# A change to a kernel

A Trainium2 kernel in Tile. Each change is traced through the code before it is run; then its result is given, and at the end why.

## The inputs

From the reference program:

~~~python
D_MODEL = 2048
BATCH = 1
SEQ = 256
DEPTH = 1
D_A = D_MODEL // 2
D_B = D_MODEL // 2
D_C = D_MODEL // 2
GROUP = 128
N_GROUPS_B = D_B // GROUP
CHUNK = 128
CONV_A = 3
CONV_C = 31
N_BRANCH = 3
D_FF = -(-8 * D_MODEL // (3 * 256)) * 256
LN_EPS = 1e-5
DEEPNORM_ALPHA = (2 * DEPTH) ** 0.25
DEEPNORM_BETA = (8 * DEPTH) ** -0.25
D_IN = 3 * D_A + 2 * D_B + 2 * D_C + N_BRANCH * D_MODEL
SPLITS = (D_A, 2 * D_A, 3 * D_A, 3 * D_A + D_B, 3 * D_A + 2 * D_B,
          3 * D_A + 2 * D_B + D_C, 3 * D_A + 2 * D_B + 2 * D_C)
kernel_name = "hybrid_gated_conv_sgu_conformer_deepnorm"
_first_inputs = setup_inputs
_narrow_inputs = setup_inputs
~~~

The reference program's inputs, by name, type and shape:

~~~text
x: float32 [1, 256, 2048]
ln_in_g: float32 [2048]
ln_in_b: float32 [2048]
w_in: float32 [1, 2048, 13312]
gate_bias: float32 [1, 6144]
conv_a_w: float32 [1, 3, 1024]
sg_ln_g: float32 [1, 1024]
sg_ln_b: float32 [1, 1024]
sg_w: float32 [1, 8, 128, 128]
sg_b: float32 [1, 8, 128]
cc_conv_w: float32 [1, 31, 1024]
cc_conv_b: float32 [1, 1024]
cc_ln_g: float32 [1, 1024]
cc_ln_b: float32 [1, 1024]
w_branch: float32 [1, 3, 1024, 2048]
w_out: float32 [1, 2048, 2048]
ln_mix_g: float32 [1, 2048]
ln_mix_b: float32 [1, 2048]
w_ffn_in: float32 [1, 2048, 11264]
w_ffn_out: float32 [1, 5632, 2048]
ln_ffn_g: float32 [1, 2048]
ln_ffn_b: float32 [1, 2048]
~~~

## The kernel

This version passes the check below.

~~~python
from contextlib import ExitStack
import concourse.bass as bass
import concourse.tile as tile
from concourse import bass_utils, mybir
from concourse.masks import make_identity
from concourse._compat import with_exitstack
F32 = mybir.dt.float32
F32R = mybir.dt.float32r
BF16 = mybir.dt.bfloat16
AF = mybir.ActivationFunctionType
ALU = mybir.AluOpType
P = 128
D = 2048
S = 256
NT = S // P
DA = D // 2
KC = 31
KA = 3
DFF = 5632
EPS = 1e-5
ALPHA = 2.0 ** 0.25
NW = 512
KT = 2
RAW_BUFS = 5
SPLIT_BUFS = 7
DMA_AHEAD = 6
SPLIT_AHEAD = 3
DEFER = 2
BACKGROUND = 2
WARM = 16
SKEW = 5
ACT_BLOCKS = (3, 2)
SKEW_IN = 4
SKEW_OUT = 6
FF_PARTS = ((0, 4), (4, 8), (8, 11))
S_PAIRS = 3
H_PAIRS = 2
SUMS_AT = 5
X_PAIRS = 2
LEAD = 6
OFF_AB, OFF_AC, OFF_AH = 0, DA, 2 * DA
OFF_BU, OFF_BV = 3 * DA, 4 * DA
OFF_CA, OFF_CG = 5 * DA, 6 * DA
OFF_G = 7 * DA
@with_exitstack
def trunk_kernel(ctx: ExitStack, tc: tile.TileContext, x, ln_in_g, ln_in_b, w_in, gate_bias,
                 conv_a_w, sg_ln_g, sg_ln_b, sg_w, sg_b, cc_conv_w, cc_conv_b, cc_ln_g, cc_ln_b,
                 w_branch, w_out, ln_mix_g, ln_mix_b, w_ffn_in, w_ffn_out, ln_ffn_g, ln_ffn_b, out):
    nc = tc.nc
    PSUM = bass.MemoryType.PSUM
    const = ctx.enter_context(tc.tile_pool(name="const", bufs=1))
    wp = ctx.enter_context(tc.tile_pool(name="wp", bufs=SPLIT_BUFS))
    act = ctx.enter_context(tc.tile_pool(name="act", bufs=1))
    tmp = ctx.enter_context(tc.tile_pool(name="tmp", bufs=8))
    small = ctx.enter_context(tc.tile_pool(name="small", bufs=4))
    small.tile([P, 32], F32, name="align", bufs=1)
    halves = [ctx.enter_context(tc.tile_pool(name=f"ps_half{i}", bufs=4, space=PSUM)) for i in range(2)]
    def acc_bank():
        return halves[0].tile([P, NW], F32, name="acc")
    def tp_bank():
        return blocks(halves[1].tile([P, NW], F32, name="acc"))
    x2d = x.rearrange("b s d -> (b s) d")
    out2d = out.rearrange("b s d -> (b s) d")
    def cols(j, w=NW):
        return slice(j * w, (j + 1) * w)
    def new_tmp():
        return tmp.tile([P, NW], F32, name="tmp")
    def blocks(ap):
        return ap.rearrange("p (b d) -> p b d", d=P)
    plan = []
    chunk = {}
    def add_chunk(key, src, n0, kt0, nk):
        chunk[key] = (len(plan), nk)
        for k in range(0, nk, KT):
            r0 = (kt0 + k) * P
            plan.append(src[r0:r0 + KT * P, n0:n0 + NW].rearrange("(k p) n -> p k n", p=P))
    block = {}
    fast = set()
    def add_block(key, src, n0, kt0, nk, pairs=0):
        rest = nk - 2 * pairs
        lead = min(LEAD, rest)
        steps, k = [("one", 2 * pairs + q) for q in range(lead)], 2 * pairs + lead
        for i in range(pairs):
            steps.append(("pair", i))
            upto = 2 * pairs + lead + (rest - lead) * (i + 1) // pairs
            steps.extend(("one", q) for q in range(k, upto))
            k = upto
        steps.extend(("one", q) for q in range(k, nk))
        block[key] = []
        for kind, q in steps:
            ks = (q,) if kind == "one" else (2 * q, 2 * q + 1)
            block[key].append((kind, q, len(plan)))
            if kind == "pair":
                fast.add(len(plan))
            for kk in ks:
                r0 = (kt0 + kk) * P
                plan.append(src[r0:r0 + P, n0:n0 + 2 * NW].rearrange("p (n c) -> p n c", c=NW))
    raw_t, split_t = {}, {}
    state = {"dma": 0, "split": 0}
    background = []
    def split_tile(t, n=KT):
        hi = wp.tile([P, KT, NW], F32R, name="whi")[:, 0:n, :]
        nc.scalar.copy(out=hi, in_=t)
        lo = wp.tile([P, KT, NW], F32R, name="wlo")[:, 0:n, :]
        nc.vector.tensor_tensor(out=lo, in0=t, in1=hi.bitcast(F32), op=ALU.subtract)
        return hi, lo
    def split_pair(t0, t1):
        b12, b11, b22, b21 = t0[:, 0, :], t0[:, 1, :], t1[:, 0, :], t1[:, 1, :]
        ts = wp.tile([P, 3, NW], F32, name="tsum", bufs=1)
        def add(out, a, b):
            nc.vector.tensor_tensor(out=out, in0=a, in1=b, op=ALU.add)
        add(ts[:, 0, :], b11, b12)
        add(b12, b12, b22)
        add(ts[:, 1, :], ts[:, 0, :], b22)
        second = split_tile(t1)
        add(ts[:, 2, :], ts[:, 1, :], b21)
        low = split_tile(ts[:, 0:2, :])
        first = split_tile(t0)
        last = split_tile(ts[:, 2:3, :], 1)
        def part(pair, i):
            return pair[0][:, i, :], pair[1][:, i, :]
        return {"b11": part(first, 1), "t3": part(first, 0), "b22": part(second, 0), "b21": part(second, 1),
                "t1": part(low, 0), "t2": part(low, 1), "t4": part(last, 0)}
    def split_one():
        j = state["split"]
        if j in fast:
            split_t[j] = split_pair(raw_t.pop(j), raw_t.pop(j + 1))
            state["split"] += 2
            return
        t = raw_t.pop(j)
        split_t[j] = split_tile(t)
        state["split"] += 1
    def load_one():
        j = state["dma"]
        t = wp.tile([P, KT, NW], F32, name="wraw", bufs=RAW_BUFS)
        nc.sync.dma_start(out=t, in_=plan[j])
        raw_t[j] = t
        state["dma"] += 1
    def may_split():
        j = state["split"]
        return j in raw_t and (j not in fast or j + 1 in raw_t)
    def pump(i):
        while state["dma"] < min(len(plan), i + 1 + DMA_AHEAD):
            while state["dma"] - state["split"] >= RAW_BUFS:
                split_one()
            load_one()
        while state["split"] < min(len(plan), i + 1 + SPLIT_AHEAD) and may_split():
            split_one()
        for _ in range(min(BACKGROUND, len(background))):
            background.pop(0)()
    def mm_tile(ps, xh, xl, t, k, hi, lo, kk, first, last):
        ts = cols(t, P)
        nc.tensor.matmul(ps, lhsT=xh[:, k, ts], rhs=hi[:, kk, :], start=first, stop=False)
        nc.tensor.matmul(ps, lhsT=xh[:, k, ts], rhs=lo[:, kk, :], start=False, stop=False)
        nc.tensor.matmul(ps, lhsT=xl[:, k, ts], rhs=hi[:, kk, :], start=False, stop=last)
    deferred = []
    clock = [0]
    def defer(fn, after=DEFER, banks=True):
        deferred.append((clock[0] + after, fn, banks))
    def run_deferred(held=False):
        due = [d for d in deferred if d[0] <= clock[0] and not (held and d[2])]
        deferred[:] = [d for d in deferred if d not in due]
        for d in due:
            d[1]()
    def gemm(key, xs, evac, skew=0):
        first_tile, nk = chunk[key]
        xh, xl = xs
        ps = [acc_bank() for _ in range(NT)]
        n = nk // KT
        for i in range(n + skew):
            if i < n:
                pump(first_tile + i)
            for t, ii in ((0, i), (1, i - skew)):
                if not 0 <= ii < n:
                    continue
                hi, lo = split_t[first_tile + ii]
                for kk in range(KT):
                    k = ii * KT + kk
                    mm_tile(ps[t], xh, xl, t, k, hi, lo, kk, k == 0, k == nk - 1)
                if ii == n - 1:
                    if t == NT - 1:
                        halves.reverse()
                    evac(t, ps[t])
            clock[0] += 1
            run_deferred()
        for i in range(n):
            split_t.pop(first_tile + i)
    def product(ps, a, b, first, last):
        (ah, al), (bh, bl) = a, b
        nc.tensor.matmul(ps, lhsT=ah, rhs=bh, start=first, stop=False)
        nc.tensor.matmul(ps, lhsT=ah, rhs=bl, start=False, stop=False)
        nc.tensor.matmul(ps, lhsT=al, rhs=bh, start=False, stop=last)
    def gemm_block(key, xs, evac, combos=None, with_sums=None):
        steps = block[key]
        xh, xl = xs
        pairs = sum(kind == "pair" for kind, _, _ in steps)
        outs = {at: acc_bank() for at in ((0, 0), (1, 0), (0, 1), (1, 1))}
        adds, shared, free_at = {}, None, 0
        def a_of(k, t):
            return xh[:, k, cols(t, P)], xl[:, k, cols(t, P)]
        def c_of(i, c):
            return combos[0][:, c, i, :], combos[1][:, c, i, :]
        for s_, (kind, q, tile_) in enumerate(steps):
            pump(tile_)
            b = split_t.pop(tile_)
            first, last = s_ == 0, s_ == len(steps) - 1
            if kind == "one":
                hi, lo = b
                for i, ((t, n), ps) in enumerate(outs.items()):
                    product(ps, a_of(q, t), (hi[:, n, :], lo[:, n, :]), first, last)
                    if last:
                        evac(i, t, n, ps, adds.get((t, n)))
            else:
                if q == 0:
                    shared = [halves[1].tile([P, NW], F32, name="acc") for _ in range(4)]
                p1, p5, p6, p7 = shared
                st, sp = q == 0, q == pairs - 1
                product(outs[0, 1], a_of(2 * q + 1, 0), b["b21"], first, last)
                product(outs[0, 0], c_of(q, 3), b["b22"], first, last)
                product(p5, c_of(q, 0), b["t1"], st, sp)
                product(p6, c_of(q, 1), b["t2"], st, sp)
                product(p1, a_of(2 * q, 0), b["b11"], st, sp)
                product(p7, c_of(q, 2), b["t3"], st, sp)
                product(outs[1, 1], a_of(2 * q + 1, 1), b["t4"], first, last)
                if sp:
                    c1, u, r, v, w = (new_tmp() for _ in range(5))
                    nc.scalar.copy(out=c1, in_=p1)
                    nc.vector.tensor_tensor(out=u, in0=p6, in1=c1, op=ALU.add)
                    nc.vector.tensor_tensor(out=r, in0=p5, in1=u, op=ALU.subtract)
                    nc.vector.tensor_tensor(out=v, in0=u, in1=p7, op=ALU.subtract)
                    nc.vector.tensor_tensor(out=w, in0=p7, in1=r, op=ALU.add)
                    adds = {(0, 1): c1, (1, 1): v, (0, 0): r, (1, 0): w}
                    free_at = s_ + 3
                    if with_sums is not None:
                        with_sums()
            clock[0] += 1 if kind == "one" else 2
            run_deferred(shared is not None and not 0 < free_at <= s_ and not last)
        halves.reverse()
    def transpose4(src):
        tp = tp_bank()
        for b in range(4):
            nc.tensor.transpose(out=tp[:, b, :], in_=src[:, b, :], identity=ident)
        return tp
    def split_to(dst, b0, t, src):
        h = dst[0][:, b0:b0 + 4, cols(t, P)]
        nc.scalar.copy(out=h, in_=src)
        nc.vector.tensor_tensor(out=dst[1][:, b0:b0 + 4, cols(t, P)], in0=src, in1=h.bitcast(F32),
                                op=ALU.subtract)
    def mean_rstd(stats, mv=None, rs=None):
        if mv is None:
            mv = small.tile([P, 2], F32, name="mv")
        nc.vector.bn_aggr(out=mv, in_=stats)
        if rs is None:
            rs = small.tile([P, 1], F32, name="rstd")
        nc.vector.tensor_scalar(out=mv[:, 1:2], in0=mv[:, 1:2], scalar1=EPS, scalar2=None, op0=ALU.add)
        nc.gpsimd.tensor_tensor(out=rs, in0=mv[:, 1:2], in1=mhalf, op=ALU.pow)
        return mv[:, 0:1], rs
    def stats_tile(name, n):
        return [small.tile([P, n, 6], F32, name=f"{name}{t}", bufs=1) for t in range(NT)]
    wi = w_in[0]
    BR_A, BR_B, BR_C = 0, 1, 2
    def plan_in(nm, off, j):
        add_chunk((nm, j), wi, off + j * NW, 0, 16)
    def plan_branch(n):
        for b in range(2):
            add_block(("g", n, b), wi, OFF_G + n * D + 2 * b * NW, 0, 16, X_PAIRS)
            add_block(("p", n, b), w_branch[0, n], 2 * b * NW, 0, 8)
    for j in range(2):
        plan_in("cg", OFF_CG, j)
        plan_in("ca", OFF_CA, j)
    for nm, off in (("bv", OFF_BV), ("bu", OFF_BU)):
        for j in range(2):
            plan_in(nm, off, j)
    plan_branch(BR_B)
    for nm, off in (("ac", OFF_AC), ("ah", OFF_AH), ("ab", OFF_AB)):
        add_block(nm, wi, off, 0, 16, X_PAIRS)
    plan_branch(BR_A)
    plan_branch(BR_C)
    add_block(("o", 0), w_out[0], 0, 0, 16, X_PAIRS)
    for j in (2, 3):
        add_chunk(("o", j), w_out[0], j * NW, 0, 16)
    for f0, f1 in FF_PARTS:
        for f in range(f0, f1, 2):
            if f + 1 == f1:
                add_chunk(("fg", f), w_ffn_in[0], f * NW, 0, 16)
                add_chunk(("fu", f), w_ffn_in[0], DFF + f * NW, 0, 16)
                continue
            if f == 0:
                add_chunk(("fg", 0), w_ffn_in[0], 0, 0, 16)
                add_chunk(("fg", 1), w_ffn_in[0], NW, 0, 16)
            else:
                add_block(("fg", f), w_ffn_in[0], f * NW, 0, 16, S_PAIRS)
            add_block(("fu", f), w_ffn_in[0], DFF + f * NW, 0, 16, S_PAIRS)
        nk = (f1 - f0) * 4
        add_block(("fo", f0, 0), w_ffn_out[0], 0, f0 * 4, nk, H_PAIRS)
        if f1 * NW < DFF:
            add_block(("fo", f0, 1), w_ffn_out[0], 2 * NW, f0 * 4, nk, H_PAIRS)
        else:
            for j in (2, 3):
                add_chunk(("fo", f0, j), w_ffn_out[0], j * NW, f0 * 4, nk)
    cwx = ExitStack()
    cwp = cwx.enter_context(tc.tile_pool(name="cwp", bufs=1))
    cw = cwp.tile([P, 8, KC + KA], F32, name="cw")
    xin = ExitStack()
    xpool = xin.enter_context(tc.tile_pool(name="xpool", bufs=1))
    xt = [xpool.tile([P, D], F32, name=f"x{t}") for t in range(NT)]
    def load_x(t):
        for c0, c1 in ((0, 2 * NW), (2 * NW, 3 * NW), (3 * NW, 4 * NW)):
            nc.sync.dma_start(out=xt[t][:, c0:c1], in_=x2d[cols(t, P), c0:c1])
    load_x(0)
    load_one()
    load_x(1)
    load_one()
    ln_rows = xpool.tile([32, P], F32, name="ln_rows")
    rows = xpool.tile([64, P], F32, name="rows")
    cwrows = xpool.tile([KC + KA, DA], F32, name="cwrows")
    sgw = xpool.tile([P, 8, P], F32, name="sgw")
    for r0, src in ((0, ln_in_g), (16, ln_in_b)):
        nc.scalar.dma_start(out=ln_rows[r0:r0 + 16, :], in_=src.rearrange("(r p) -> r p", p=P))
    ident = const.tile([P, P], F32, name="ident")
    make_identity(nc, ident)
    mhalf = const.tile([P, 1], F32, name="mhalf")
    nc.vector.memset(mhalf, -0.5)
    warm = const.tile([P, 1], F32, name="warm")
    nc.scalar.activation(out=warm, in_=mhalf, func=AF.Sigmoid)
    mv_in = [const.tile([P, 2], F32, name=f"mvin{t}") for t in range(NT)]
    rs_in = [const.tile([P, 1], F32, name=f"rsin{t}") for t in range(NT)]
    prm = const.tile([P, 96], F32, name="prm")
    PR_ING, PR_INB, PR_MG, PR_MB, PR_SGB, PR_CB, PR_CLG, PR_CLB = 0, 16, 32, 48, 64, 72, 80, 88
    def pcol(base, b):
        return prm[:, base + b:base + b + 1]
    zero = xpool.tile([P, NW], BF16, name="zero")
    nc.vector.memset(zero, 0.0)
    wps = acc_bank()
    for i in range(WARM):
        nc.tensor.matmul(wps, lhsT=zero[:, 0:P], rhs=zero, start=i == 0, stop=i == WARM - 1)
    tp = tp_bank()
    nc.tensor.transpose(out=tp[:, 0, 0:32], in_=ln_rows, identity=ident[0:32, 0:32])
    nc.scalar.copy(out=prm[:, 0:32], in_=tp[:, 0, 0:32])
    def norm_transposed(dst, q, t, src, mu, rs, pg, pb, out_xhat, act=2, y=None):
        nc.vector.tensor_scalar(out=out_xhat, in0=src, scalar1=mu, scalar2=rs,
                                op0=ALU.subtract, op1=ALU.mult)
        tp = transpose4(blocks(out_xhat))
        y = blocks(new_tmp()) if y is None else y
        for b in range(4):
            g, bb = pcol(pg, 4 * q + b), pcol(pb, 4 * q + b)
            if b < act:
                nc.scalar.activation(out=y[:, b, :], in_=tp[:, b, :], func=AF.Identity, scale=g, bias=bb)
            else:
                nc.vector.tensor_scalar(out=y[:, b, :], in0=tp[:, b, :], scalar1=g, scalar2=bb,
                                        op0=ALU.mult, op1=ALU.add)
        split_to(dst, 4 * q, t, y)
    def new_xt(pool):
        return (pool.tile([P, 16, S], F32R, name="th"), pool.tile([P, 16, S], F32R, name="tl"))
    def token_sums(dst, q, y0, y1, n):
        a11, a12, a21, a22 = y0[:, 0:2 * n:2, :], y0[:, 1:2 * n:2, :], y1[:, 0:2 * n:2, :], y1[:, 1:2 * n:2, :]
        xa, xb = (new_tmp().rearrange("p (c b d) -> p c b d", c=2, d=P)[:, :, 0:n, :] for _ in range(2))
        x1, x2, x3, x4 = xa[:, 0], xa[:, 1], xb[:, 0], xb[:, 1]
        for o, p_, q_, op in ((x1, a21, a22, ALU.subtract), (x2, x1, a11, ALU.subtract),
                              (x3, a21, a11, ALU.subtract), (x4, a12, x2, ALU.add)):
            nc.vector.tensor_tensor(out=o, in0=p_, in1=q_, op=op)
        for c, o in ((0, xa), (2, xb)):
            h = dst[0][:, c:c + 2, q:q + n, :]
            nc.scalar.copy(out=h, in_=o)
            nc.vector.tensor_tensor(out=dst[1][:, c:c + 2, q:q + n, :], in0=o, in1=h.bitcast(F32), op=ALU.subtract)
    xT = new_xt(act)
    def new_sums():
        return tuple(act.tile([P, 4, H_PAIRS, P], F32R, name=f"sum{i}") for i in range(2))
    xTS = new_sums()
    x_kept = [blocks(xpool.tile([P, NW], F32, name=f"xk{t}")) for t in range(NT)]
    def x_stats(t):
        st = xpool.tile([P, 4, 6], F32, name=f"st{t}")
        for q in range(4):
            nc.vector.bn_stats(out=st[:, q, :], in_=xt[t][:, cols(q)])
        return mean_rstd(st, mv_in[t], rs_in[t])
    def x_norm(t, q):
        mu, rs = x_ms[t]
        norm_transposed(xT, q, t, xt[t][:, cols(q)], mu, rs, PR_ING, PR_INB, new_tmp(), act=ACT_BLOCKS[t],
                        y=x_kept[t] if q == 0 else None)
    x_ms = [x_stats(0)]
    x_norm(0, 0)
    split_one()
    x_norm(0, 1)
    split_one()
    x_norm(0, 2)
    x_ms.append(x_stats(1))
    for t, q in ((1, 0), (0, 3), (1, 1), (1, 2), (1, 3)):
        x_norm(t, q)
    for r0, n, src in ((PR_MG, 16, ln_mix_g[0]), (PR_MB, 16, ln_mix_b[0]), (PR_CB, 8, cc_conv_b[0]),
                       (PR_CLG, 8, cc_ln_g[0]), (PR_CLB, 8, cc_ln_b[0])):
        nc.sync.dma_start(out=rows[r0 - 32:r0 - 32 + n, :], in_=src.rearrange("(r p) -> r p", p=P))
    nc.sync.dma_start(out=rows[PR_SGB - 32:PR_SGB - 24, :], in_=sg_b[0])
    nc.sync.dma_start(out=cwrows[0:KC, :], in_=cc_conv_w[0])
    nc.sync.dma_start(out=cwrows[KC:KC + KA, :], in_=conv_a_w[0])
    nc.sync.dma_start(out=sgw, in_=sg_w[0].rearrange("g t s -> t g s"))
    br = ExitStack()
    brp = None
    cc_tok, cc_stats = [], stats_tile("cst", 2)
    b_ln, wT = [], []
    def more_params():
        nonlocal brp
        tp = tp_bank()
        nc.tensor.transpose(out=tp[:, 0, 0:64], in_=rows, identity=ident[0:64, 0:64])
        nc.vector.tensor_copy(out=prm[:, 32:96], in_=tp[:, 0, 0:64])
        for b0 in range(0, 8, 2):
            tp = tp_bank()
            for b in range(2):
                nc.tensor.transpose(out=tp[:, b, 0:KC + KA], in_=cwrows[:, cols(b0 + b, P)],
                                    identity=ident[0:KC + KA, 0:KC + KA])
            nc.vector.tensor_copy(out=cw[:, b0:b0 + 2, :], in_=tp[:, 0:2, 0:KC + KA])
        nc.gpsimd.affine_select(out=sgw, in_=sgw, pattern=[[0, 8], [-1, P]], base=0, channel_multiplier=1,
                                compare_op=ALU.is_ge, fill=0.0)
        tps = [transpose4(sgw[:, b0:b0 + 4, :]) for b0 in range(0, 8, 4)]
        xin.close()
        brp = br.enter_context(tc.tile_pool(name="brp", bufs=1))
        wT.append(blocks(brp.tile([P, D], F32, name="merged0")[:, 0:DA]))
        for i, tp in enumerate(tps):
            nc.scalar.copy(out=wT[0][:, 4 * i:4 * i + 4, :], in_=tp)
        for src in (sg_ln_g, sg_ln_b):
            t_ = brp.tile([P, DA], F32, name="tok", bufs=2)
            nc.scalar.dma_start(out=t_, in_=src[0:1].broadcast_to([P, DA]))
            b_ln.append(t_)
    defer(lambda: token_sums(xTS, 0, x_kept[0], x_kept[1], X_PAIRS), SUMS_AT, False)
    defer(more_params, SUMS_AT + 1)
    def branch_c_chunk(j):
        sig, st = {}, {}
        def evac_cg(t, ps):
            sig[t] = new_tmp()
            nc.scalar.activation(out=sig[t], in_=ps, func=AF.Sigmoid)
        gemm(("cg", j), xT, evac_cg, skew=SKEW_IN if j == 0 else 0)
        def evac_ca(t, ps):
            y = new_tmp()
            nc.vector.tensor_tensor(out=y, in0=ps, in1=sig[t], op=ALU.mult)
            def later():
                if t == 0:
                    st["pad"] = brp.tile([P, 4, KC + 1 + S], F32, name="pad", bufs=2)
                    nc.vector.memset(st["pad"][:, :, 0:KC - 1], 0.0)
                tp = transpose4(blocks(y))
                nc.scalar.copy(out=st["pad"][:, :, KC - 1 + t * P:KC - 1 + (t + 1) * P], in_=tp)
                if t == NT - 1:
                    queue_conv(st["pad"])
            defer(later)
        def queue_conv(pad):
            def tap(q, b):
                if q == 0 and b == 0:
                    st["cv"] = brp.tile([P, 4, S], F32, name="cv", bufs=2)
                cv, w_ = st["cv"], cw[:, 4 * j + b, q:q + 1]
                if q == 0:
                    nc.vector.tensor_scalar(out=cv[:, b, :], in0=pad[:, b, 0:S], scalar1=w_,
                                            scalar2=pcol(PR_CB, 4 * j + b), op0=ALU.mult, op1=ALU.add)
                else:
                    nc.vector.scalar_tensor_tensor(out=cv[:, b, :], in0=pad[:, b, q:q + S], scalar=w_,
                                                   in1=cv[:, b, :], op0=ALU.mult, op1=ALU.add)
            def back():
                if not cc_tok:
                    cc_tok.extend(brp.tile([P, DA], F32, name="tok", bufs=2) for _ in range(NT))
                for t in range(NT):
                    tp = transpose4(st["cv"][:, :, cols(t, P)])
                    dst = cc_tok[t][:, cols(j)]
                    nc.scalar.copy(out=blocks(dst), in_=tp)
                    nc.vector.bn_stats(out=cc_stats[t][:, j, :], in_=dst)
            for q in range(KC):
                for b in range(4):
                    background.append(lambda q=q, b=b: tap(q, b))
            background.append(lambda: defer(back))
        gemm(("ca", j), xT, evac_ca)
    for j in range(2):
        branch_c_chunk(j)
    def finish_c(y):
        for t in range(NT):
            mu, rs = mean_rstd(cc_stats[t])
            nc.vector.tensor_scalar(out=cc_tok[t], in0=cc_tok[t], scalar1=mu, scalar2=rs,
                                    op0=ALU.subtract, op1=ALU.mult)
        for b0 in range(0, 8, 2):
            tp = tp_bank().rearrange("p (b t) d -> p b (t d)", b=2)
            for b in range(2):
                for t in range(NT):
                    nc.tensor.transpose(out=tp[:, b, cols(t, P)], in_=cc_tok[t][:, cols(b0 + b, P)],
                                        identity=ident)
            z, sg = new_tmp().rearrange("p (b s) -> p b s", b=2), new_tmp().rearrange("p (b s) -> p b s", b=2)
            for b in range(2):
                nc.vector.tensor_scalar(out=z[:, b, :], in0=tp[:, b, :], scalar1=pcol(PR_CLG, b0 + b),
                                        scalar2=pcol(PR_CLB, b0 + b), op0=ALU.mult, op1=ALU.add)
            nc.scalar.activation(out=sg, in_=z, func=AF.Sigmoid)
            nc.vector.tensor_tensor(out=z, in0=z, in1=sg, op=ALU.mult)
            h = y[0][:, b0:b0 + 2, :]
            nc.scalar.copy(out=h, in_=z)
            nc.vector.tensor_tensor(out=y[1][:, b0:b0 + 2, :], in0=z, in1=h.bitcast(F32), op=ALU.subtract)
    def new_y():
        return (brp.tile([P, 8, S], F32R, name="yh"), brp.tile([P, 8, S], F32R, name="yl"))
    vt = {(t, j): brp.tile([P, NW], F32, name="gate", bufs=4) for t in range(NT) for j in range(2)}
    bst_ = brp.tile([P, 64], F32, name="bst")
    bst = [bst_[:, 12 * t:12 * t + 12].rearrange("p (j s) -> p j s", s=6) for t in range(NT)]
    for j in range(2):
        def evac_bv(t, ps, j=j):
            nc.scalar.copy(out=vt[t, j], in_=ps)
            nc.vector.bn_stats(out=bst[t][:, j, :], in_=vt[t, j])
        gemm(("bv", j), xT, evac_bv)
    def norm_v(t, j, mu, rs):
        v = vt[t, j]
        return [lambda: nc.vector.scalar_tensor_tensor(out=v, in0=v, scalar=mu, in1=b_ln[0][:, cols(j)],
                                                       op0=ALU.subtract, op1=ALU.mult),
                lambda: nc.vector.scalar_tensor_tensor(out=v, in0=v, scalar=rs, in1=b_ln[1][:, cols(j)],
                                                       op0=ALU.mult, op1=ALU.add)]
    b_ms = [mean_rstd(bst[t]) for t in range(NT)]
    background[:0] = [f for j in range(2) for t in range(NT) for f in norm_v(t, j, *b_ms[t])]
    yb = new_y()
    for j in range(2):
        def evac_bu(t, ps, j=j):
            u = new_tmp()
            nc.scalar.copy(out=u, in_=ps)
            def later():
                mx = tp_bank()
                for b in range(4):
                    nc.tensor.matmul(mx[:, b, :], lhsT=wT[0][:, 4 * j + b, :], rhs=vt[t, j][:, cols(b, P)],
                                     start=True, stop=True)
                for b in range(4):
                    nc.vector.scalar_tensor_tensor(out=u[:, cols(b, P)], in0=mx[:, b, :],
                                                   scalar=pcol(PR_SGB, 4 * j + b), in1=u[:, cols(b, P)],
                                                   op0=ALU.add, op1=ALU.mult)
                defer(lambda: split_to(yb, 4 * j, t, transpose4(blocks(u))), 3)
            defer(later, 3 + t)
        gemm(("bu", j), xT, evac_bu)
    merged = [brp.tile([P, D], F32, name=f"merged{t}") for t in range(NT)]
    def total(ps, add):
        if add is None:
            return ps
        c = new_tmp()
        nc.vector.tensor_tensor(out=c, in0=ps, in1=add, op=ALU.add)
        return c
    def to_left(dst, sums, k, t, a, after):
        def go():
            tp = transpose4(blocks(a))
            if k > 0:
                split_to(dst, 4 * k, t, tp)
                return
            y = kept[t] = blocks(new_tmp())
            nc.scalar.copy(out=y, in_=tp)
            split_to(dst, 0, t, y)
            if t == NT - 1:
                defer(lambda: token_sums(sums, 0, kept[0], kept[1], H_PAIRS), 1, False)
        defer(go, after)
    kept = {}
    def branch(n, y, first, mT=None):
        for b in range(2):
            gates = {}
            gb = []
            def load_bias(o=n * D + 2 * b * NW):
                for i in range(2):
                    gb.append(new_tmp())
                    nc.gpsimd.dma_start(out=gb[i], in_=gate_bias[0:1, o + i * NW:o + (i + 1) * NW].broadcast_to([P, NW]))
            def evac_g(i, t, h, ps, add):
                g = gates[t, h] = brp.tile([P, NW], F32, name="gate", bufs=4)
                nc.vector.tensor_tensor(out=g, in0=total(ps, add), in1=gb[h], op=ALU.add)
                nc.scalar.activation(out=g, in_=g, func=AF.Sigmoid)
            gemm_block(("g", n, b), xT, evac_g, xTS, load_bias)
            if b == 1 and mT is not None:
                mT.extend(new_xt(act))
                mTS.extend(new_sums())
                later = late[:]
                late.clear()
                for i, f in enumerate(later):
                    f(DEFER + i)
            def evac_p(i, t, h, ps, add):
                j = 2 * b + h
                m = merged[t][:, cols(j)]
                z = gates[t, h]
                if first:
                    nc.vector.tensor_tensor(out=m, in0=ps, in1=z, op=ALU.mult)
                else:
                    nc.vector.tensor_tensor(out=z, in0=ps, in1=z, op=ALU.mult)
                    nc.vector.tensor_tensor(out=m, in0=m, in1=z, op=ALU.add)
                if mT is not None:
                    def move(after):
                        to_left(mT, mTS, j, t, m, after)
                    if b == 0:
                        late.append(move)
                    else:
                        move(DEFER + 1 + i)
            gemm_block(("p", n, b), y(), evac_p)
    late, mTS = [], []
    branch(BR_B, lambda: yb, True)
    ya = new_y()
    ac, pads, cvs = {}, {}, {}
    def evac_ac(i, t, h, ps, add):
        a = ac[t, h] = brp.tile([P, NW], F32, name="gate", bufs=4)
        if add is None:
            nc.scalar.copy(out=a, in_=ps)
        else:
            nc.vector.tensor_tensor(out=a, in0=ps, in1=add, op=ALU.add)
    gemm_block("ac", xT, evac_ac, xTS)
    def evac_ah(i, t, h, ps, add):
        u = ac[t, h]
        nc.vector.tensor_tensor(out=u, in0=total(ps, add), in1=u, op=ALU.mult)
        def later():
            if h not in pads:
                pads[h] = brp.tile([P, 4, KC + 1 + S], F32, name="pad", bufs=2)
                nc.vector.memset(pads[h][:, :, 0:KA - 1], 0.0)
            pad = pads[h]
            tp = transpose4(blocks(u))
            nc.scalar.copy(out=pad[:, :, KA - 1 + t * P:KA - 1 + (t + 1) * P], in_=tp)
            if t < NT - 1:
                return
            cv = cvs[h] = brp.tile([P, 4, S], F32, name="cv", bufs=2)
            for q in range(KA):
                for b in range(4):
                    w_ = cw[:, 4 * h + b, KC + q:KC + q + 1]
                    if q == 0:
                        nc.vector.tensor_scalar(out=cv[:, b, :], in0=pad[:, b, 0:S], scalar1=w_,
                                                scalar2=None, op0=ALU.mult)
                    else:
                        nc.vector.scalar_tensor_tensor(out=cv[:, b, :], in0=pad[:, b, q:q + S], scalar=w_,
                                                       in1=cv[:, b, :], op0=ALU.mult, op1=ALU.add)
        defer(later, DEFER + i)
    gemm_block("ah", xT, evac_ah, xTS)
    def evac_ab(i, t, h, ps, add):
        a = total(ps, add)
        if add is None:
            a = new_tmp()
            nc.scalar.copy(out=a, in_=ps)
        def later():
            tp = transpose4(blocks(a))
            z = blocks(a)
            nc.vector.tensor_tensor(out=z, in0=tp, in1=cvs[h][:, :, cols(t, P)], op=ALU.mult)
            split_to(ya, 4 * h, t, z)
        defer(later, DEFER + i)
    gemm_block("ab", xT, evac_ab, xTS)
    branch(BR_A, lambda: ya, False)
    while background:
        background.pop(0)()
    yc, mT = [], []
    def prepare_c():
        yc.extend(new_y())
        finish_c(yc)
    defer(prepare_c, 3)
    branch(BR_C, lambda: yc, False, mT)
    ffp = None
    R, x2T, xS = [], [], []
    def open_ffn():
        nonlocal ffp
        br.close()
        cwx.close()
        ffp = ctx.enter_context(tc.tile_pool(name="ffp", bufs=1))
        ffp.tile([P, 16], F32, name="align")
        x2T.extend(new_xt(ffp))
        R.extend(ffp.tile([P, D], F32, name=f"R{t}") for t in range(NT))
        xS.extend(ffp.tile([P, 4, S_PAIRS, P], F32R, name=f"xS{i}") for i in range(2))
    defer(open_ffn, 1)
    def bcast(src, j):
        t_ = new_tmp()
        nc.gpsimd.dma_start(out=t_, in_=src[0:1, cols(j)].broadcast_to([P, NW]))
        return t_
    stm = stats_tile("stm", 4)
    lg2, lb2 = (a.rearrange("(o d) -> o d", o=1) for a in (ln_in_g, ln_in_b))
    def residual_rows(j):
        for t in range(NT):
            nc.gpsimd.dma_start(out=R[t][:, cols(j)], in_=x2d[cols(t, P), cols(j)])
    def residual(j, wait):
        gj, bj = bcast(lg2, j), bcast(lb2, j)
        def go():
            for t in range(NT):
                xr = R[t][:, cols(j)]
                nc.vector.scalar_tensor_tensor(out=xr, in0=xr, scalar=mv_in[t][:, 0:1], in1=gj,
                                               op0=ALU.subtract, op1=ALU.mult)
                nc.vector.scalar_tensor_tensor(out=xr, in0=xr, scalar=rs_in[t], in1=bj,
                                               op0=ALU.mult, op1=ALU.add)
        defer(go, wait, False)
    def evac_o(t, j, ps, add=None):
        dst = R[t][:, cols(j)]
        nc.vector.scalar_tensor_tensor(out=dst, in0=dst, scalar=ALPHA, in1=total(ps, add),
                                       op0=ALU.mult, op1=ALU.add)
        nc.vector.bn_stats(out=stm[t][:, j, :], in_=dst)
        if j < 3:
            return
        mu, rs = mean_rstd(stm[t])
        for q in range(4):
            r_ = R[t][:, cols(q)]
            y = None
            if 2 * q < S_PAIRS:
                y = kept[t, q] = blocks(ffp.tile([P, NW], F32, name="a", bufs=4))
            norm_transposed(x2T, q, t, r_, mu, rs, PR_MG, PR_MB, r_, y=y)
        if t == NT - 1:
            for q in range((S_PAIRS + 1) // 2):
                defer(lambda q=q: token_sums(xS, 2 * q, kept[0, q], kept[1, q], min(2, S_PAIRS - 2 * q)), 6 + q, False)
    for j, at in enumerate((2, 4, 8, 10)):
        defer(lambda j=j: residual_rows(j), at, False)
    for j, at in enumerate((5, 7, 15, 17)):
        defer(lambda j=j: residual(j, 4), at, False)
    gemm_block(("o", 0), mT, lambda i, t, h, ps, add: evac_o(t, h, ps, add), mTS)
    for j in (2, 3):
        gemm(("o", j), mT, lambda t, ps, j=j: evac_o(t, j, ps), skew=SKEW if j == 3 else 0)
    def mix_residual(j):
        gj, bj = bcast(ln_mix_g, j), bcast(ln_mix_b, j)
        def go():
            for t in range(NT):
                cs = R[t][:, cols(j)]
                nc.vector.scalar_tensor_tensor(out=cs, in0=cs, scalar=ALPHA, in1=gj, op0=ALU.mult, op1=ALU.mult)
                nc.vector.scalar_tensor_tensor(out=cs, in0=bj, scalar=ALPHA, in1=cs, op0=ALU.mult, op1=ALU.add)
        defer(go, 3, False)
    stf = stats_tile("stm", 4)
    f_ln = {}
    def silu(ps, add=None):
        c = total(ps, add)
        a = ffp.tile([P, NW], F32, name="a", bufs=4)
        nc.scalar.activation(out=a, in_=c, func=AF.Sigmoid)
        nc.vector.tensor_tensor(out=a, in0=c, in1=a, op=ALU.mult)
        return a
    def gated(a, ps, add=None):
        nc.vector.tensor_tensor(out=a, in0=total(ps, add), in1=a, op=ALU.mult)
    def add_out(t, j, ps):
        r_ = R[t][:, cols(j)]
        nc.vector.tensor_tensor(out=r_, in0=r_, in1=ps, op=ALU.add)
        if not last_part:
            return
        nc.vector.bn_stats(out=stf[t][:, j, :], in_=r_)
        if j < 3:
            return
        mu, rs = mean_rstd(stf[t])
        for q in range(4):
            r_ = R[t][:, cols(q)]
            nc.vector.scalar_tensor_tensor(out=r_, in0=r_, scalar=mu, in1=f_ln[0, q],
                                           op0=ALU.subtract, op1=ALU.mult)
            nc.vector.scalar_tensor_tensor(out=r_, in0=r_, scalar=rs, in1=f_ln[1, q],
                                           op0=ALU.mult, op1=ALU.add)
            (nc.sync, nc.scalar)[q % 2].dma_start(out=out2d[cols(t, P), cols(q)], in_=r_)
    for f0, f1 in FF_PARTS:
        hT, hS = new_xt(act), new_sums()
        last_part = f1 * NW == DFF
        for f in range(f0, f1, 2):
            gate = {}
            if f == 0 or f + 1 == f1:
                for n in range(min(2, f1 - f)):
                    def evac_fg(t, ps, n=n):
                        gate[t, n] = silu(ps)
                    gemm(("fg", f + n), x2T, evac_fg, skew=SKEW if f + n == 0 else 0)
            else:
                def evac_fgb(i, t, n, ps, add):
                    gate[t, n] = silu(ps, add)
                gemm_block(("fg", f), x2T, evac_fgb, xS)
            if f < 4:
                for j in range(f, f + 2):
                    defer(lambda j=j: mix_residual(j), 2 + 2 * (j - f), False)
            if f + 1 == f1:
                def evac_fu(t, ps):
                    gated(gate[t, 0], ps)
                    to_left(hT, hS, f - f0, t, gate[t, 0], DEFER + t)
                gemm(("fu", f), x2T, evac_fu)
            else:
                def evac_fub(i, t, n, ps, add):
                    gated(gate[t, n], ps, add)
                    to_left(hT, hS, f + n - f0, t, gate[t, n], DEFER + 1 + i)
                gemm_block(("fu", f), x2T, evac_fub, xS)
        for b in range(2):
            if b == 1 and last_part:
                for i, src in enumerate((ln_ffn_g, ln_ffn_b)):
                    for q in range(4):
                        f_ln[i, q] = bcast(src, q)
                for j in (2, 3):
                    gemm(("fo", f0, j), hT, lambda t, ps, j=j: add_out(t, j, ps), skew=SKEW_OUT if j == 3 else 0)
            else:
                gemm_block(("fo", f0, b), hT, lambda i, t, n, ps, add, b=b: add_out(t, 2 * b + n, total(ps, add)), hS)
_INS = ["x", "ln_in_g", "ln_in_b", "w_in", "gate_bias", "conv_a_w", "sg_ln_g", "sg_ln_b", "sg_w", "sg_b",
        "cc_conv_w", "cc_conv_b", "cc_ln_g", "cc_ln_b", "w_branch", "w_out", "ln_mix_g", "ln_mix_b",
        "w_ffn_in", "w_ffn_out", "ln_ffn_g", "ln_ffn_b"]
_OUTS = [((1, 256, 2048), "float32")]
def kernel(**inputs):
    import numpy as _np
    import concourse.bacc as _bacc
    import concourse.tile as _tile
    from concourse import mybir as _mybir
    from concourse.bass_utils import run_bass_kernel_spmd as _run
    nc = _bacc.Bacc("TRN2", target_bir_lowering=False, num_devices=1)
    arrays, args = {}, []
    for name in _INS:
        a = _np.ascontiguousarray(inputs[name])
        arrays[f"in_{name}_dram"] = a
        args.append(nc.dram_tensor(f"in_{name}_dram", a.shape, _mybir.dt.from_np(a.dtype), kind="ExternalInput").ap())
    for i, (shape, dtype) in enumerate(_OUTS):
        dt = _mybir.dt.from_np(_np.dtype(dtype))
        args.append(nc.dram_tensor(f"out_{i}_dram", shape, dt, kind="ExternalOutput").ap())
    with _tile.TileContext(nc) as tc:
        trunk_kernel(tc, *args)
    r = _run(nc, [arrays], core_ids=[0])
    got = tuple(r.results[0][f"out_{i}_dram"] for i in range(len(_OUTS)))
    return got[0]
~~~

## The check

Each version is built for the chip and then run in the instruction-level simulator with its race detector on. The run must end, and the outputs must be finite and agree with the reference within bounds. A version can fail by a data race, a semaphore race, a deadlock, NaN or inf, wrong values, a read of memory that it has not written, or a refusal by the build. The simulator fills memory that was never written with NaN and refuses most reads of bytes that still belong to an earlier tile. Tile gives a tile its slot at its first write; tiles of one tag take their slots in the order in which the code first writes them, while other ready work may be reordered; a deadlock over slots is found when the kernel is built.

## Change 1, to the kernel above

~~~diff
--- before.py
+++ after.py
@@ -22,7 +22,7 @@
 NW = 512
 KT = 2
 RAW_BUFS = 5
-SPLIT_BUFS = 7
+SPLIT_BUFS = 6
 DMA_AHEAD = 6
 SPLIT_AHEAD = 3
 DEFER = 2
@@ -36,8 +36,9 @@
 S_PAIRS = 3
 H_PAIRS = 2
 SUMS_AT = 5
-X_PAIRS = 2
+X_PAIRS = 4
 LEAD = 6
+LEAD_G = 4
 OFF_AB, OFF_AC, OFF_AH = 0, DA, 2 * DA
 OFF_BU, OFF_BV = 3 * DA, 4 * DA
 OFF_CA, OFF_CG = 5 * DA, 6 * DA
@@ -76,9 +77,9 @@
             plan.append(src[r0:r0 + KT * P, n0:n0 + NW].rearrange("(k p) n -> p k n", p=P))
     block = {}
     fast = set()
-    def add_block(key, src, n0, kt0, nk, pairs=0):
+    def add_block(key, src, n0, kt0, nk, pairs=0, lead=LEAD):
         rest = nk - 2 * pairs
-        lead = min(LEAD, rest)
+        lead = min(lead, rest)
         steps, k = [("one", 2 * pairs + q) for q in range(lead)], 2 * pairs + lead
         for i in range(pairs):
             steps.append(("pair", i))
@@ -98,29 +99,32 @@
     raw_t, split_t = {}, {}
     state = {"dma": 0, "split": 0}
     background = []
-    def split_tile(t, n=KT):
-        hi = wp.tile([P, KT, NW], F32R, name="whi")[:, 0:n, :]
+    def split_tile(t):
+        hi = wp.tile([P, KT, NW], F32R, name="whi")
         nc.scalar.copy(out=hi, in_=t)
-        lo = wp.tile([P, KT, NW], F32R, name="wlo")[:, 0:n, :]
+        lo = wp.tile([P, KT, NW], F32R, name="wlo")
         nc.vector.tensor_tensor(out=lo, in0=t, in1=hi.bitcast(F32), op=ALU.subtract)
         return hi, lo
     def split_pair(t0, t1):
         b12, b11, b22, b21 = t0[:, 0, :], t0[:, 1, :], t1[:, 0, :], t1[:, 1, :]
-        ts = wp.tile([P, 3, NW], F32, name="tsum", bufs=1)
+        ts = wp.tile([P, NW], F32, name="tsum", bufs=1)
         def add(out, a, b):
             nc.vector.tensor_tensor(out=out, in0=a, in1=b, op=ALU.add)
-        add(ts[:, 0, :], b11, b12)
+        add(ts, b11, b12)
         add(b12, b12, b22)
-        add(ts[:, 1, :], ts[:, 0, :], b22)
         second = split_tile(t1)
-        add(ts[:, 2, :], ts[:, 1, :], b21)
-        low = split_tile(ts[:, 0:2, :])
         first = split_tile(t0)
-        last = split_tile(ts[:, 2:3, :], 1)
+        add(b22, ts, b22)
+        add(b21, b22, b21)
+        low = split_tile(t1)
+        hi = wp.tile([P, NW], F32R, name="thi", bufs=1)
+        nc.scalar.copy(out=hi, in_=ts)
+        lo = wp.tile([P, NW], F32R, name="tlo", bufs=1)
+        nc.vector.tensor_tensor(out=lo, in0=ts, in1=hi.bitcast(F32), op=ALU.subtract)
         def part(pair, i):
             return pair[0][:, i, :], pair[1][:, i, :]
         return {"b11": part(first, 1), "t3": part(first, 0), "b22": part(second, 0), "b21": part(second, 1),
-                "t1": part(low, 0), "t2": part(low, 1), "t4": part(last, 0)}
+                "t1": (hi, lo), "t2": part(low, 0), "t4": part(low, 1)}
     def split_one():
         j = state["split"]
         if j in fast:
@@ -217,11 +221,11 @@
                 st, sp = q == 0, q == pairs - 1
                 product(outs[0, 1], a_of(2 * q + 1, 0), b["b21"], first, last)
                 product(outs[0, 0], c_of(q, 3), b["b22"], first, last)
-                product(p5, c_of(q, 0), b["t1"], st, sp)
-                product(p6, c_of(q, 1), b["t2"], st, sp)
                 product(p1, a_of(2 * q, 0), b["b11"], st, sp)
                 product(p7, c_of(q, 2), b["t3"], st, sp)
+                product(p6, c_of(q, 1), b["t2"], st, sp)
                 product(outs[1, 1], a_of(2 * q + 1, 1), b["t4"], first, last)
+                product(p5, c_of(q, 0), b["t1"], st, sp)
                 if sp:
                     c1, u, r, v, w = (new_tmp() for _ in range(5))
                     nc.scalar.copy(out=c1, in_=p1)
@@ -263,7 +267,7 @@
         add_chunk((nm, j), wi, off + j * NW, 0, 16)
     def plan_branch(n):
         for b in range(2):
-            add_block(("g", n, b), wi, OFF_G + n * D + 2 * b * NW, 0, 16, X_PAIRS)
+            add_block(("g", n, b), wi, OFF_G + n * D + 2 * b * NW, 0, 16, X_PAIRS, LEAD_G if b else LEAD)
             add_block(("p", n, b), w_branch[0, n], 2 * b * NW, 0, 8)
     for j in range(2):
         plan_in("cg", OFF_CG, j)
@@ -273,10 +277,10 @@
             plan_in(nm, off, j)
     plan_branch(BR_B)
     for nm, off in (("ac", OFF_AC), ("ah", OFF_AH), ("ab", OFF_AB)):
-        add_block(nm, wi, off, 0, 16, X_PAIRS)
+        add_block(nm, wi, off, 0, 16, X_PAIRS, LEAD if nm == "ab" else LEAD_G)
     plan_branch(BR_A)
     plan_branch(BR_C)
-    add_block(("o", 0), w_out[0], 0, 0, 16, X_PAIRS)
+    add_block(("o", 0), w_out[0], 0, 0, 16, H_PAIRS)
     for j in (2, 3):
         add_chunk(("o", j), w_out[0], j * NW, 0, 16)
     for f0, f1 in FF_PARTS:
@@ -365,9 +369,9 @@
             nc.vector.tensor_tensor(out=dst[1][:, c:c + 2, q:q + n, :], in0=o, in1=h.bitcast(F32), op=ALU.subtract)
     xT = new_xt(act)
     def new_sums():
-        return tuple(act.tile([P, 4, H_PAIRS, P], F32R, name=f"sum{i}") for i in range(2))
+        return tuple(act.tile([P, 4, X_PAIRS, P], F32R, name=f"sum{i}") for i in range(2))
     xTS = new_sums()
-    x_kept = [blocks(xpool.tile([P, NW], F32, name=f"xk{t}")) for t in range(NT)]
+    x_kept = [[blocks(xpool.tile([P, NW], F32, name=f"xk{t}{q}")) for q in range(2)] for t in range(NT)]
     def x_stats(t):
         st = xpool.tile([P, 4, 6], F32, name=f"st{t}")
         for q in range(4):
@@ -376,7 +380,7 @@
     def x_norm(t, q):
         mu, rs = x_ms[t]
         norm_transposed(xT, q, t, xt[t][:, cols(q)], mu, rs, PR_ING, PR_INB, new_tmp(), act=ACT_BLOCKS[t],
-                        y=x_kept[t] if q == 0 else None)
+                        y=x_kept[t][q] if q < 2 else None)
     x_ms = [x_stats(0)]
     x_norm(0, 0)
     split_one()
@@ -420,8 +424,9 @@
             t_ = brp.tile([P, DA], F32, name="tok", bufs=2)
             nc.scalar.dma_start(out=t_, in_=src[0:1].broadcast_to([P, DA]))
             b_ln.append(t_)
-    defer(lambda: token_sums(xTS, 0, x_kept[0], x_kept[1], X_PAIRS), SUMS_AT, False)
-    defer(more_params, SUMS_AT + 1)
+    for q in range(2):
+        defer(lambda q=q: token_sums(xTS, 2 * q, x_kept[0][q], x_kept[1][q], 2), SUMS_AT + q, False)
+    defer(more_params, SUMS_AT + 2)
     def branch_c_chunk(j):
         sig, st = {}, {}
         def evac_cg(t, ps):
~~~

### Trace

1. The diff in order.
 - `SPLIT_BUFS` 7→6: tags `whi`, `wlo`.
 - `X_PAIRS` 2→4, new `LEAD_G = 4`: step lists of blocks `g`, `ac`, `ah`, `ab`.
 - `add_block` gains `lead`.
 - `split_tile` loses `n`.
 - `split_pair`: `tsum` shrinks to `[P, NW]`, t2 and t4 are formed in place in `t1`, new tags `thi`, `tlo` (bufs=1).
 - `gemm_block`: the seven products are reordered.
 - `("o", 0)` uses `H_PAIRS`.
 - `new_sums` has `X_PAIRS` columns; `x_kept` has two tiles per t; `token_sums` is deferred twice; `more_params` moves one tick later.

2. Values in `split_pair`. Before: t1=b11+b12, t2=t1+b22, t4=t2+b21, t3=b12+b22. Now `add(ts, b11, b12)`, then `add(b12, b12, b22)` gives t3, and `second = split_tile(t1)` captures the original b22 and b21. Then `add(b22, ts, b22)` gives t2, and `add(b21, b22, b21)` gives t2+b21=t4. `low = split_tile(t1)` returns t2 at index 0 and t4 at index 1, as the dictionary says. Does the overwrite race with the reads of `second`? All are tracked accesses of one tile, so ScalarE's copy and VectorE's subtraction are ordered before the adds. `thi` and `tlo` are [128,512] and serve as rhs without indexing. The values agree.

3. Operands. `nc.scalar.copy` writes F32R in SBUF, and the VectorE subtraction has two SBUF inputs starting at partition 0, so the quadrant condition in the Trainium skill's VectorE page is not met. `hi.bitcast(F32)` is now called on a tile rather than a slice; tiles already take view methods directly (`new_tmp().rearrange`). No fault shows there.

4. Steps of a block with nk=16, pairs=4. Lead 6: rest=8, ones 8..13, k=14; `upto` is 14, 15, 15, 16. The list is six ones, pair 0, pair 1, one 14, pair 2, pair 3, one 15: 12 steps. Lead 4: ones 8..11, then pair/one four times, also 12. The last step is a one, so `evac` runs; the first is a one, so `first` never falls on a pair. Pair q covers k=2q, 2q+1, up to 7, and ones cover 8..15: each k occurs once.

5. Sums. `xTS` is [P,4,4,P]. q=0 writes pair columns 0:2 from blocks 0..3; q=1 writes 2:4 from blocks 4..7 in `x_kept[t][1]`, which `x_norm(t, 1)` wrote. `c_of(q, c)` reads columns 0..3, all written. `mTS` and `hS` write only 0:2, and their readers ("o",0 and "fo") have two pairs. The old `X_PAIRS` there would have read unwritten columns; `H_PAIRS` closes that. Ticks 5 and 6 precede `more_params` at 7, so `xin.close()` follows both reads. The first gemm reverses `halves` only at i=11, so tick 7 uses the same half throughout.

6. Space, bytes per partition. wp was 28+28+20+6=82 KiB and is now 24+24+20+2+2+2=74 KiB. `act` grows from 32+8 to 32+16 KiB. The net is 0 in both the `brp` and `ffp` phases. `xpool` grows 4 KiB to about 35 KiB, where `brp`, about 65 KiB, later stands. No new peak.

7. Do six split slots suffice under skew? SKEW=5, n=8: at i the tiles i-5..i are wanted, six. SKEW_OUT=6 occurs only at the final "fo" chunk, nk=12, n=6, so at most six tiles exist. Closed. For adjacent pairs, `pump` splits to j+4, which is two pairs, three `whi` each: six. The seventh waits for an older matmul that depends on no later split.

8. `thi` with one slot: pair p+1's copy waits for pair p's p5 product, later in program order. That product needs pair p's own operands and PSUM only. Nothing it needs depends on the waiting copy, so ready matmuls go first; no cycle. `tsum` of p+2 waits for `tlo` of p+1, the same chain.

9. Fewer steps means fewer `pump` calls, hence slower draining of `background`. The first conv queues after cg1 i=0. Pumps 7+8+16=31 pop 62; bu's 16 pop 8 norms and 24 taps, total 86. gB0 →110, pB0 →126, gB1 →150, pB1 →166, ac →190, ah →214, ab →238, gA0 step 5 →250. So `back` of j=1 is deferred at gA0 step 5 and, held by `shared`, runs at that block's last step. With 14-step blocks the count reaches 250 at ab step 9, so `back` ran at the end of ab.

10. Does this close a cycle? The A branch's second `cv` is first written in ab; `later` of ab, i=2,3 (gA0 steps 2 and 3), holds two tp banks until it reads `cvs[1]`. The `shared` tiles need all four banks, and `back`'s tp tiles come after them. If `cvs[1]` could only take the slot of C's second `cv`, this would stick. But slots come from a free pool: `cvs[0]` is released once i=0,1 multiply by it (gA0 steps 0 and 1), neither depending on `cvs[1]`. That slot serves. `pad` likewise: `pads[0]` frees after its three taps. The cycle is open, at the cost of one wait.

11. Other held work. yb's last `split_to` falls due at gB0 step 5, before the pair at 6; ah's `later` ends at ab step 4, ab's at gA0 step 3, all lead 6. Blocks with lead 4 have no bank work deferred into them, except `back` of j=0 at gB1 step 0, before its first pair. `prepare_c` runs at gC0 step 2, after `while background` and after `back`.

12. Products reordered: each of p1, p5, p6, p7 and the outs banks still gets its start and stop by `st`, `sp`, `first`, `last`. Each tile is its own bank, so the PSUM page's zero-region rule is kept. Combination reads follow all seven products.

13. Forecast: no certain fault. The riskiest new access is the late `cv`/`pad` slot exchange of step 10, closed by `cvs[0]`'s release through the two h=0 multiplies; a slot deadlock at build is the residual. The in-place sums are closed by `second = split_tile(t1)` standing before `add(b22, ts, b22)`. A pass is expected.

Verdict before the run: it passes the check (chance of passing: 77 in 100).

### Result

The version passed the check. It also gave the right result on a Trainium2 chip.

## Why change 1 passed

A near version read memory that it had not written, or went out of bounds:

~~~text
RuntimeError: Attempt to read data for sbuf tensor th_6173 (id: 1157) accessed memory that's potentially conflicting with
  - th_138 (line 359, id: 24)
~~~

From that version to this one (the hunks that bear on the fault; 4 others are left out):

~~~diff
--- before.py
+++ after.py
@@ -35,5 +35,5 @@
 FF_PARTS = ((0, 4), (4, 8), (8, 11))
 S_PAIRS = 3
-H_PAIRS = 3
+H_PAIRS = 2
 SUMS_AT = 5
 X_PAIRS = 4
@@ -281,5 +281,5 @@
     plan_branch(BR_A)
     plan_branch(BR_C)
-    add_block(("o", 0), w_out[0], 0, 0, 16, X_PAIRS)
+    add_block(("o", 0), w_out[0], 0, 0, 16, H_PAIRS)
     for j in (2, 3):
         add_chunk(("o", j), w_out[0], j * NW, 0, 16)
@@ -297,8 +297,7 @@
             add_block(("fu", f), w_ffn_in[0], DFF + f * NW, 0, 16, S_PAIRS)
         nk = (f1 - f0) * 4
-        h_pairs = min(H_PAIRS, nk // 4 - 1)
-        add_block(("fo", f0, 0), w_ffn_out[0], 0, f0 * 4, nk, h_pairs)
+        add_block(("fo", f0, 0), w_ffn_out[0], 0, f0 * 4, nk, H_PAIRS)
         if f1 * NW < DFF:
-            add_block(("fo", f0, 1), w_ffn_out[0], 2 * NW, f0 * 4, nk, h_pairs)
+            add_block(("fo", f0, 1), w_ffn_out[0], 2 * NW, f0 * 4, nk, H_PAIRS)
         else:
             for j in (2, 3):
~~~

The place that could most easily break is the lead of `("o", 0)`. The last `evac_p` calls `move(DEFER + 1 + i)`, so at clock c they fall due at c+3 to c+6. After lead step s of `("o", 0)` the clock is c+2+s. Blocks 8 to 11 of `mT` are therefore written after steps 1 (t=0) and 2 (t=1), and blocks 12 to 15 after steps 3 and 4.

With `H_PAIRS` = 2 the lead reads q=4 to 9. Blocks 4 to 7 were moved during the preceding `p` block, and q=8 comes at step 4. The near version passed `X_PAIRS` = 4, whose lead starts at q=8, so step 0 read block 8 of `mT` before its write. `th` has one slot, and those bytes still belonged to `xT`. That fits the message: `th_6173` is likely `mT`, `th_138` likely `xT`.

Its `fo` blocks with three pairs lead with q=6, so in those with b=0 step 2 would read block 8 for t=1, which is written only after that step. Not run: the simulator stopped earlier. Two pairs cure this as well. The deciding rule, that a read traced before its write finds, in a slot that an earlier tile filled, bytes that still belong to that tile, fits the message and the stated check.

The trace in hindsight. The forecast was right, but the trace never tested when `mT` and `hT` are written against the lead that reads them. Step 5 came nearest: it credits `H_PAIRS` with avoiding "unwritten columns" of the sums. That is true of this code, yet it leaves out the left-operand blocks on which the near version failed.

Step 11 is false in "ah's `later` ends at ab step 4": i=3 is due at c+5 and the clock after step s is c+2+s, so it ends at step 3. The conclusion, before the pair at step 6, stands.

The counts in steps 4, 6, 7 and 9 recount correctly. The result settles the slot doubts of steps 7, 8 and 10: the build found no cycle.

To carry over. When a change alters the pair count of a block whose left operand is filled by deferred work, list which blocks its lead steps read first and compare each with the tick after which that block is written.
